# A change to a kernel

A Trainium2 kernel in Tile for eight cores. Each change is traced through the code before it is run; then its result is given, and at the end why.

## The inputs

From the reference program:

~~~python
D_MODEL = 1024
BATCH = 1
SEQ = 1024
DEPTH = 1
CHUNK = 64
N_META = 16
HEAD_DIM = 64
SB_HEADS = 8
SWA_HEADS = 8
SWA_KV_HEADS = 2
SWA_GROUP = SWA_HEADS // SWA_KV_HEADS
SB_WIDTH = SB_HEADS * HEAD_DIM
SWA_WIDTH = SWA_HEADS * HEAD_DIM
SWA_KV_WIDTH = SWA_KV_HEADS * HEAD_DIM
MIX_WIDTH = SB_WIDTH + SWA_WIDTH
IN_WIDTH = 3 * SB_WIDTH + SWA_WIDTH + 2 * SWA_KV_WIDTH
IN_SPLITS = (SB_WIDTH, 2 * SB_WIDTH, 3 * SB_WIDTH, 3 * SB_WIDTH + SWA_WIDTH,
             3 * SB_WIDTH + SWA_WIDTH + SWA_KV_WIDTH)
SB_BLOCK = 128
WINDOW = 128
WINDOW_CHUNKS = WINDOW // CHUNK
ROPE_THETA = 10000.0
PEER_HEADS = 8
PEER_N_KEYS = 128
PEER_N_EXPERTS = PEER_N_KEYS * PEER_N_KEYS
PEER_KEY_DIM = 128
PEER_HALF = PEER_KEY_DIM // 2
PEER_TOPK = 16
PEER_TOKEN_BLOCK = 128
RMS_EPS = 1e-6
kernel_name = 'hybrid_stickbreak_swa_sink_peer_block'
_drawn_inputs = setup_float32
def setup_float32(seed: int = 0) -> dict:
    key = jax.random.key(0)
    ks = jax.random.split(key, 16)
    f32 = jnp.float32
    nrm = lambda k, shape, s: jax.random.normal(k, shape, f32) * s
    return {
        'x': nrm(ks[0], (BATCH, SEQ, D_MODEL), 1.0),
        'meta_tokens': nrm(ks[1], (N_META, D_MODEL), 1.0),
        'ln_mix': 1.0 + nrm(ks[2], (DEPTH, D_MODEL), 0.02),
        'w_in': nrm(ks[3], (DEPTH, D_MODEL, IN_WIDTH), D_MODEL ** -0.5),
        'sb_out_norm': 1.0 + nrm(ks[4], (DEPTH, SB_WIDTH), 0.02),
        'swa_out_norm': 1.0 + nrm(ks[5], (DEPTH, SWA_WIDTH), 0.02),
        'sinks': nrm(ks[6], (DEPTH, SWA_HEADS), 0.5),
        'w_out': nrm(ks[7], (DEPTH, MIX_WIDTH, D_MODEL), MIX_WIDTH ** -0.5),
        'ln_ffn': 1.0 + nrm(ks[8], (DEPTH, D_MODEL), 0.02),
        'peer_query': nrm(ks[9], (DEPTH, D_MODEL, PEER_HEADS * PEER_KEY_DIM), D_MODEL ** -0.5),
        'peer_sub_keys': nrm(ks[10], (DEPTH, PEER_HEADS, 2, PEER_N_KEYS, PEER_HALF), PEER_HALF ** -0.5),
        'expert_u': nrm(ks[11], (DEPTH, PEER_N_EXPERTS, D_MODEL), D_MODEL ** -0.5),
        'expert_v': nrm(ks[12], (DEPTH, PEER_N_EXPERTS, D_MODEL), 0.1),
        'final_norm': 1.0 + nrm(ks[13], (D_MODEL,), 0.02),
    }
def setup_float32(seed=0):
    import zlib
    import numpy as np
    out = dict(_drawn_inputs(seed))
    spreads = {}
    factors = {'sb_out_norm': 17.387,
     'swa_out_norm': 16.875,
     'sinks': 8.0,
     'ln_ffn': 30.244,
     'final_norm': 7.559}
    for name, (base, spread) in spreads.items():
        noise = np.random.default_rng([zlib.crc32(name.encode()), seed]).standard_normal(out[name].shape)
        drawn = base * np.exp(spread * noise) if base else spread * noise
        out[name] = __import__('jax').numpy.asarray(drawn.astype(out[name].dtype))
    for name, factor in factors.items():
        out[name] = (out[name] * factor).astype(out[name].dtype)
    return out
def setup_inputs():
    return {k: jnp.asarray(v).astype(jnp.bfloat16) for k, v in setup_float32(0).items()}
~~~

## The kernel

This version passes the check below. Parts that the changes do not touch are left out, as marked.

~~~python
from contextlib import ExitStack
import numpy as np
import ml_dtypes
import concourse.bass as bass
from concourse import mybir
from concourse.kernels.custom_comms.mesh import (
    tile_mesh_allgather_device,
    tile_mesh_alltoall_device,
)
F32 = mybir.dt.float32
BF = mybir.dt.bfloat16
I32 = mybir.dt.int32
AF = mybir.ActivationFunctionType
ALU = mybir.AluOpType
AX = mybir.AxisListType
GROUPS = [list(range(8))]
NEG = -1e30
NTOK = 1152
EPS = 1e-6
def input_shard_spec():
    axes = ("core_a", "core_b", "hbm")
    return {"x": (None, axes, None), "expert_u": (None, axes, None), "expert_v": (None, axes, None)}
def _consts():
# ... lines 24 to 26 left out
    c["ident"] = np.eye(128).astype(bf)
    ge = (i[:, None] >= i[None, :]).astype(np.float32)
    c["tri"] = (-ge).astype(bf)
    c["negones"] = (-np.ones((128, 128))).astype(bf)
# ... lines 31 to 41 left out
    c["iota128"] = np.tile(np.arange(128, dtype=np.float32), (128, 1)).astype(bf)
    c["iota16"] = np.tile(np.arange(16, dtype=np.float32), (128, 1)).astype(bf)
    c["iotai"] = np.tile(np.arange(128, dtype=np.int32), (128, 1))
# ... lines 45 to 51 left out
    c["codes"] = np.tile(np.array(codes, dtype=np.int32), (128, 1))
# ... lines 53 to 61 left out
    c["sel16"] = sel16.reshape(128, 256).astype(bf)
    c["blk"] = (i[:, None] % 32 == i[None, :] % 32).astype(np.float32)
    c["blk16"] = (i[:64, None] // 4 == i[None, :64] // 4).astype(np.float32)
    pos = np.zeros(NTOK)
    pos[:1024] = 16 + np.arange(1024)
    pos[1024:1040] = np.arange(16)
    inv = 10000.0 ** (-np.arange(32) / 32)
    ang = np.concatenate([inv, inv, inv, inv])[:, None] * pos[None, :]
    sgn = np.where((i % 64) < 32, -1.0, 1.0)[:, None]
    qs = np.where(i < 64, 0.125, 1.0)[:, None]
    c["cost"] = (np.cos(ang) * qs).astype(np.float32)
    c["sint"] = (np.sin(ang) * sgn * qs).astype(np.float32)
    return c
def kernel(tc, ins, outs):
    with ExitStack() as region:
        _body(tc, ins, outs[0], region)
def _body(tc, ins, out, region):
    nc = tc.nc
    V, S, G, T = nc.vector, nc.scalar, nc.gpsimd, nc.tensor
    pid = nc.partition_id()
    kv = pid // 4
    C = _consts()
    with ExitStack() as top:
        const = top.enter_context(tc.sbuf_pool(name="const", bufs=1))
        persist = top.enter_context(tc.sbuf_pool(name="persist", bufs=1))
        ov = top.enter_context(tc.sbuf_pool(name="ov", bufs=1))
        un = top.enter_context(tc.sbuf_pool(name="un", bufs=1))
        ps = top.enter_context(tc.psum_pool(name="ps", bufs=1))
        ld = nc.sync.dma_start
        ET = mybir.EngineType
        def order(*engines):
            region.close()
            region.enter_context(tc.manual_schedule(engines=set(engines)))
        order(ET.PE, ET.DVE, ET.Activation, ET.Pool, ET.SP)
        def load_const(name, ld=ld):
            a = C[name]
            dt = {"float32": F32, "int32": I32}.get(str(a.dtype), BF)
            d = nc.inline_tensor(a, name="c_" + name)
            t = const.tile(list(a.shape), dt, name="k_" + name)
            ld(out=t[:], in_=d[:])
            return t
        def bank(shape, dt, name, tag):
            return ps.tile(shape, dt, name=name, tag=tag)
        UT = persist.tile([128, 8, 2048], BF, name="UT")
        unat = persist.tile([128, 16, 1024], BF, name="unat")
        act = unat[:].rearrange("p e (f r t) -> p e f r t", f=2, r=8)
        h4 = persist.tile([128, 3, 256], F32, name="h4")
        h4b = persist.tile([64, 2, 256], F32, name="h4b")
        gfin4 = persist.tile([128, 256], BF, name="gfin4")
        gfin4b = persist.tile([64, 256], BF, name="gfin4b")
        WQ = un.tile([128, 8, 1024], BF, name="WQ", offset=0)
        mhalf = persist.tile([128, 1], F32, name="mhalf")
        G.memset(mhalf[:], -0.5)
        def rstd(dst, ssq, n):
            V.tensor_scalar(dst, ssq, 1.0 / n, EPS, ALU.mult, ALU.add)
            return G.tensor_tensor(dst, dst, mhalf[0 : dst.shape[0], :].broadcast_to(list(dst.shape)), ALU.pow)
        mx = ExitStack()
        mp = mx.enter_context(tc.sbuf_pool(name="mix", bufs=1))
        ob_ = mx.enter_context(tc.sbuf_pool(name="ovb", bufs=1))
        epst = const.tile([128, 1], F32, name="epst")
        tbl2 = const.tile([128, 1], F32, name="tbl2")
        warm = mp.tile([128, 512], BF, name="warm")
        V.memset(warm[:], 0.0)
        V.memset(epst[:], EPS)
        tbl = mp.tile([128, 1], F32, name="tbl")
        def table(fn):
            S.activation(tbl[:], mhalf[:], fn)
        table(AF.Softplus)
        xown = ob_.tile([128, 1024], BF, name="xown", offset=15360)
        ld(out=xown[:], in_=ins["x"][0])
        gmix = ov.tile([128, 1024], BF, name="gmix", offset=0)
        nc.scalar.dma_start(out=gmix[:], in_=ins["ln_mix"][0].partition_broadcast(128))
        ident = load_const("ident", nc.scalar.dma_start)
        xm = ov.tile([16, 1024], BF, name="xm", offset=2048)
        nc.scalar.dma_start(out=xm[:], in_=ins["meta_tokens"][:, :])
        wt = ob_.tile([128, 8, 384], BF, name="wt", offset=0)
        wsrc = ins["w_in"][0].rearrange("(k p) c -> p k c", p=128)
        offs = [pid * 64, pid * 64 + 512, pid * 64 + 1536, kv * 64 + 2048, pid * 64 + 1024, kv * 64 + 2176]
        def load_w(n):
            ld(out=wt[:, :, 64 * n : 64 * n + 64], in_=wsrc[:, :, bass.ds(offs[n], 64)])
        for n in range(4):
            load_w(n)
        QA = mp.tile([128, 1024], BF, name="QA")
        KA = mp.tile([128, NTOK], BF, name="KA")
        QB = [mp.tile([128, 1024], BF, name=f"QB{n}") for n in range(2)]
        KB = mp.tile([128, NTOK], BF, name="KB")
        junk = ov.tile([128, 1024], BF, name="junk", offset=12288)
        vsb = mp.tile([128, 9, 128], BF, name="vsb")
        vpos = mp.tile([128, 9, 128], BF, name="vpos")
        vsbh = mp.tile([128, 8, 64], BF, name="vsbh")
        pp = [mp.tile([128, 256], BF, name=f"pp{n}") for n in range(3)]
        pT = [mp.tile([128, 384], BF, name=f"pT{n}") for n in range(3)]
        def spin(n, tag):
            pd = bank([128, 512], F32, "pd", tag)
            for _ in range(n):
                T.matmul(pd[:], warm[:, 0:128], warm[:], start=True, stop=True)
        ssq = mp.tile([128, 3], F32, name="ssq")
        r = mp.tile([128, 2], F32, name="r")
        xo = ov.tile([128, 1024], BF, name="xo", offset=10240)
        xom = ov.tile([16, 1024], BF, name="xom", offset=6144)
        hTo = mp.tile([128, 8, 128], BF, name="hTo")
        hT = [ov.tile([128, 8, 2, 128], BF, name=f"hT{f}", offset=20480 + 4096 * f) for f in range(4)]
        hTm = ov.tile([128, 8, 128], BF, name="hTm", offset=36864)
        G.memset(QA[64:128, :], 0.0)
        for t_ in (KA[64:128, :], KA[0:64, 1040:NTOK], QB[0][:], QB[1][:], hTm[:], vpos[:, 8, :]):
            V.memset(t_, 0.0)
        G.memset(KB[64:128, :], 0.0)
        hTf = [t_[:].rearrange("p r k t -> p r (k t)") for t_ in hT]
        gx = ExitStack()
        cc = gx.enter_context(tc.collective(replica_groups=GROUPS, shared_outs=hTf, sems=4))
        spin(10, "z0")
        S.activation(junk[:, 0:512], xown[:, 0:512], AF.Square, scale=1.0 / 32, accum_out=ssq[:, 0:1])
        V.scalar_tensor_tensor(junk[:, 512:1024], xown[:, 512:1024], 1.0 / 1024, xown[:, 512:1024], ALU.mult, ALU.mult, accum_out=ssq[:, 1:2])
        V.tensor_scalar(r[:, 0:1], ssq[:, 1:2], ssq[:, 0:1], EPS, ALU.add, ALU.add)
        G.tensor_tensor(r[:, 0:1], r[:, 0:1], mhalf[:], ALU.pow)
        S.activation(junk[0:16, :], xm[:], AF.Square, accum_out=ssq[0:16, 2:3])
        for f in range(4):
            ks = slice(256 * f, 256 * f + 256)
            V.scalar_tensor_tensor(xo[:, ks], xown[:, ks], r[:, 0:1], gmix[:, ks], ALU.mult, ALU.mult)
            pt = bank([128, 2, 128], BF, "pt", ("tp", "po", "sc", "u")[f])
            for k in range(2):
                T.transpose(pt[:, k, :], xo[:, 256 * f + 128 * k : 256 * f + 128 * k + 128], ident[:])
            S.copy(hTo[:, 2 * f : 2 * f + 2, :], pt[:])
            inc = cc.remote_dma_broadcast_einops(hTf[f], hTo[:, 2 * f : 2 * f + 2, :].rearrange("p k t -> p (k t)"), remote_sem=cc.sems[f], repeat="R p f -> S p R f")
            if f == 1:
                rstd(r[0:16, 1:2], ssq[0:16, 2:3], 1024)
        for f in range(4):
            cc.wait_inc(cc.sems[f], inc, acquire=[hTf[f]])
        gx.close()
        V.scalar_tensor_tensor(xom[:], xm[:], r[0:16, 1:2], gmix[0:16, :], ALU.mult, ALU.mult)
        G.memset(vsbh[0:64, 0, :], 0.0)
        for n in range(3):
            G.memset(pp[n][:, 144:256], 0.0)
            G.memset(pT[n][:, 0:256], 0.0)
        spin(4, "z0")
        gate = mp.tile([1, 2], BF, name="gate")
        ld(out=gate[:], in_=hT[0][0:1, 0, 0, 0:2])
        load_w(4)
        load_w(5)
        cost = ob_.tile([128, NTOK], F32, name="cost", offset=6144)
        sint = ob_.tile([128, NTOK], F32, name="sint", offset=10752)
        perm = load_const("perm")
        ld(out=cost[:], in_=nc.inline_tensor(C["cost"], name="c_cost")[:])
        ld(out=sint[:], in_=nc.inline_tensor(C["sint"], name="c_sint")[:])
        swamask = load_const("swamask")
        tri = load_const("tri")
        negones = load_const("negones")
        snk = const.tile([128, 1], BF, name="snk")
        goa = const.tile([128, 8], BF, name="goa")
        with nc.allow_non_contiguous_dma("small"):
            ld(out=snk[:], in_=ins["sinks"][0:1, bass.ds(pid, 1)].partition_broadcast(128).rearrange("p a b -> p (a b)"))
            ld(out=goa[0:64, :], in_=ins["sb_out_norm"][0].rearrange("(r p) -> p r", p=64))
            ld(out=goa[64:128, :], in_=ins["swa_out_norm"][0].rearrange("(r p) -> p r", p=64))
# ... lines 215 to 218 left out
        sub = mp.tile([128, 16, 64], BF, name="sub")
        PJ = {}
        def proj(kind, hb, f):
            if f == 0:
                PJ[kind, hb] = bank([128, 512], F32, "pj", {"a": ("oa0", "oa1"), "b": ("sc", "u")}[kind][hb])
            c = {"a": 0, "b": 128}[kind]
            for k in range(2):
                T.matmul(PJ[kind, hb][:], wt[:, 2 * f + k, c : c + 128], hT[f][:, 4 * hb : 4 * hb + 4, k, :], start=f == 0 and k == 0, stop=f == 3 and k == 1)
        def evac_a(hb):
            cs = slice(512 * hb, 512 * hb + 512)
            S.activation(QA[0:64, cs], PJ["a", hb][0:64, :], AF.Copy, scale=0.125)
            V.tensor_copy(KA[0:64, 512 * hb + 16 : 512 * hb + 528], PJ["a", hb][64:128, :])
        def rope1(lo, n, pj):
            raw = mp.tile([128, 512], BF, name="raw", tag="raw", bufs=2)
            V.tensor_copy(raw[:, 0:n], pj)
            t1 = mp.tile([128, 512], F32, name="t1", tag="t1", bufs=2)
            V.tensor_tensor(t1[:, 0:n], pj, cost[:, lo : lo + n], ALU.mult)
            return lo, n, raw, t1
        def rope2(lo, n, raw, t1):
            hi = lo + n
            pw = bank([128, 512], F32, "pw", "sc" if n == 16 else "oa0")
            T.matmul(pw[:, 0:n], perm[:], raw[:, 0:n], start=True, stop=True)
            t2 = mp.tile([128, 512], F32, name="t2", tag="t2", bufs=2)
            V.tensor_tensor(t2[:, 0:n], pw[:, 0:n], sint[:, lo:hi], ALU.mult)
            if lo != 512:
                rope_k(lo, n, t1, t2)
            return lo, n, t1, t2
        def rope_k(lo, n, t1, t2, a=0):
            G.tensor_tensor(KB[0:64, lo + a : lo + n], t1[64:128, a:n], t2[64:128, a:n], ALU.add)
        def rope3(lo, n, t1, t2, ms=(0, 1)):
            hi = lo + n
            if hi <= 1024:
                for m in ms:
                    d, x, y = [v.rearrange("p (i two c) -> p i two c", two=2, c=64)[:, :, m, :] for v in (QB[m][0:64, lo:hi], t1[0:64, 0:n], t2[0:64, 0:n])]
                    V.tensor_tensor(d, x, y, ALU.add)
        def proj_v(hb, b):
            if b == 0:
                PJ["v", hb] = bank([128, 4, 128], F32, "pv", ("po", "oa1")[hb])
            for k in range(8):
                T.matmul(PJ["v", hb][:, b, :], hT[k // 2][:, 4 * hb + b, k % 2, :], wt[:, k, 256:384], start=k == 0, stop=k == 7)
        def evac_v(hb):
            V.tensor_copy(vsb[:, 4 * hb : 4 * hb + 4, :], PJ["v", hb][:])
            ld(out=vpos[16:128, 4 * hb : 4 * hb + 4, :], in_=vsb[0:112, 4 * hb : 4 * hb + 4, :])
            ld(out=vpos[0:16, 4 * hb + 1 : 4 * hb + 5, :], in_=vsb[112:128, 4 * hb : 4 * hb + 4, :])
            n1 = 4 - hb
            G.tensor_copy(vsbh[0:64, 4 * hb + 1 : 4 * hb + 1 + n1, :], vsb[64:128, 4 * hb : 4 * hb + n1, 64:128])
            G.tensor_copy(vsbh[64:128, 4 * hb : 4 * hb + 4, :], vsb[0:64, 4 * hb : 4 * hb + 4, 64:128])
        def zmat(zt, j, lo, hi, last):
            T.matmul(zt[:, lo % 512 : lo % 512 + hi - lo], KA[:, 128 * j : 128 * j + 128], QA[:, lo:hi], start=True, stop=last)
        def first(j):
            return max(0, 128 * j - 16)
        def causal(j, tile, off, lo, hi):
            hi = min(hi, 128 * j + 112)
            if lo < hi:
                ap = tile[:, lo - off : hi - off]
                G.affine_select(ap, ap, [[1, hi - lo]], ALU.is_gt, 0.0, base=lo + 16 - 128 * j, channel_multiplier=-1)
        SP = {}
        TS = {}
        spo = 0
        for j in range(9):
            c0 = first(j)
            SP[j] = (ov.tile([128, 1024 - c0], BF, name=f"sp{j}", offset=spo), c0)
            spo += 2 * (1024 - c0)
            if 1 <= j < 8:
                TS[j] = (ov.tile([128, 1024 - c0], BF, name=f"ts{j}", offset=spo), c0)
# ... lines 284 to 286 left out
        def part(tt, lo, hi):
            return tt[0][:, lo - tt[1] : hi - tt[1]]
        nz = [0]
        def zbank():
            nz[0] += 1
            return bank([128, 512], F32, "zt", ("z0", "z1")[nz[0] % 2])
        def span(hb, j):
            return max(first(j), 512 * hb), 512 * hb + 512
        def soft(hb, j):
            lo, hi = span(hb, j)
            zt = zbank()
            zmat(zt, j, lo, hi, True)
            S.activation(part(SP[j], lo, hi), zt[:, lo % 512 : lo % 512 + hi - lo], AF.Softplus)
            causal(j, SP[j][0], SP[j][1], lo, hi)
        def suffix(hb, j):
            lo, hi = span(hb, j)
            c1 = min(hi, max(lo, first(j + 1)))
            if c1 > lo:
                V.tensor_copy(part(TS[j], lo, c1), part(SP[j], lo, c1))
            if c1 < hi:
                V.tensor_tensor(part(TS[j], c1, hi), part(SP[j], c1, hi), part(TS[j + 1], c1, hi), ALU.add)
        pm = bank([128, 3, 128], F32, "pm", "tp")
        def proj_m(n):
            for k in range(8):
                if n < 2:
                    T.matmul(pm[:, n, 0:16], wt[:, k, 128 * n : 128 * n + 128], hTm[:, k, 0:16], start=k == 0, stop=k == 7)
                else:
                    T.matmul(pm[:, 2, :], hTm[:, k, :], wt[:, k, 256:384], start=k == 0, stop=k == 7)
        proj("a", 0, 0)
# ... lines 316 to 353 left out
        soft(1, 4)
        rope3(*rope2(*b0))
        suffix(0, 2)
        suffix(0, 1)
        proj_v(0, 1)
        soft(1, 3)
        b1 = rope1(512, 512, PJ["b", 1][:])
        proj_v(0, 2)
        soft(1, 2)
# ... lines 363 to 371 left out
        suffix(1, 4)
        V.tensor_copy(vsb[:, 8, :], pm[:, 2, :])
        V.tensor_copy(vpos[0:16, 0, :], pm[0:16, 2, :])
        sinkf = const.tile([128, 1], F32, name="sinkf")
        V.tensor_copy(sinkf[:], snk[:])
        b1 = rope2(*b1)
        proj_v(1, 0)
        table(AF.Exp)
        WO = ov.tile([128, 8, 1024], BF, name="WO", offset=38912)
        wov = ins["w_out"][0].rearrange("(s r p) c -> s p r c", s=2, p=64)
        gffn = ob_.tile([128, 1024], BF, name="gffn", offset=12288)
# ... lines 383 to 385 left out
        goaf = const.tile([128, 8], F32, name="goaf")
        SK = ov.tile([128, 8, 256], BF, name="SK", offset=16384)
        osend = mp.tile([128, 8, 128], BF, name="osend")
        nmx = mp.tile([128, 8], F32, name="nmx")
        den = mp.tile([128, 8], F32, name="den")
        es = mp.tile([128, 8], F32, name="es")
        po = bank([128, 8, 64], F32, "po", "po")
        def swa_s(i):
            sc = bank([128, 512], F32, "sc", ("sc", "u")[i % 2])
            cols = slice(128 * i, 128 * i + 128)
            if i == 0:
                T.matmul(sc[:, 0:128], ident[:], swamask[:, 0:128], start=True, stop=False)
                T.matmul(sc[:, 64:128], QB[0][:, cols], KB[:, 0:64], start=False, stop=False)
            else:
                T.matmul(sc[:, 0:128], QB[0][:, cols], KB[:, 128 * i - 64 : 128 * i + 64], start=True, stop=False)
            T.matmul(sc[:, 0:128], QB[1][:, cols], KB[:, cols], start=False, stop=True)
            T.matmul(sc[:, 128:144], QB[0][:, cols], KB[:, 1024:1040], start=True, stop=False)
            T.matmul(sc[:, 128:144], QB[1][:, cols], KB[:, 1024:1040], start=False, stop=True)
            mxr = mp.tile([128, 1], F32, name="mxr", tag="mxr", bufs=2)
            V.tensor_reduce(mxr[:], sc[:, 0:144], AX.X, ALU.max)
            V.tensor_scalar(nmx[:, i : i + 1], mxr[:], sinkf[:], -1.0, ALU.max, ALU.mult)
            S.activation(pp[i % 3][:, 0:144], sc[:, 0:144], AF.Exp, bias=nmx[:, i : i + 1], accum_out=den[:, i : i + 1])
        def swa_t(i):
            ptp = bank([128, 2, 128], BF, "ptp", "tp")
            for w in range(2):
                T.transpose(ptp[:, w, :], pp[i % 3][:, 128 * w : 128 * w + 128], ident[:])
            V.tensor_copy(pT[i % 3][:].rearrange("p (s w) -> p s w", s=2)[:, :, 0:64], ptp[:, 0, :].rearrange("p (s w) -> p s w", s=2))
            V.tensor_copy(pT[i % 3][:, 256:384], ptp[:, 1, :])
        def swa_p(i):
            t = pT[i % 3]
            T.matmul(po[:, i, :], t[:, 0:128], vsbh[:, i, :], start=True, stop=False)
            T.matmul(po[:, i, :], t[:, 128:256], vsb[:, i, 64:128], start=False, stop=False)
            T.matmul(po[:, i, :], t[:, 256:384], vsb[:, 8, 64:128], start=False, stop=True)
        ob = mp.tile([128, 8, 64], BF, name="ob")
        def swa_end0():
            S.activation(es[:], nmx[:], AF.Exp, bias=sinkf[:])
            V.tensor_tensor(den[:], den[:], es[:], ALU.add)
            V.reciprocal(den[:], den[:])
        def swa_norm():
            V.tensor_tensor(ob[:], po[:], den[:].unsqueeze(2).broadcast_to([128, 8, 64]), ALU.mult)
        def swa_end1():
            obT = bank([64, 1024], BF, "obT", "tp")
            for i in range(8):
                T.transpose(obT[:, 128 * i : 128 * i + 128], ob[:, i, :], ident[:])
            V.tensor_copy(osend[64:128, :, :], obT[:].rearrange("p (s t) -> p s t", s=8))
        oa = {}
        def w_scores(hb, j):
            lo, hi = span(hb, j)
            zt = zbank()
            zmat(zt, j, lo, hi, False)
            c1 = max(lo, first(j + 1))
            T.matmul(zt[:, lo % 512 : lo % 512 + hi - lo], tri[:], part(SP[j], lo, hi), start=False, stop=j == 8 or c1 >= hi)
            if j < 8 and c1 < hi:
                T.matmul(zt[:, c1 % 512 : c1 % 512 + hi - c1], negones[:], part(TS[j + 1], c1, hi), start=False, stop=True)
            w = mp.tile([128, 512], BF, name="w", tag="w", bufs=4)
            S.activation(w[:, 0 : hi - lo], zt[:, lo % 512 : lo % 512 + hi - lo], AF.Exp)
            causal(j, w, lo, lo, hi)
            return hb, j, lo, hi, w
        def w_values(hb, j, lo, hi, w):
            if hb not in oa:
                oa[hb] = bank([128, 512], F32, f"oa{hb}", f"oa{hb}")
            T.matmul(oa[hb][:, lo % 512 : lo % 512 + hi - lo], vpos[:, j, :], w[:, 0 : hi - lo], start=j == 3 * hb, stop=j == 4 - 4 * hb)
            if j == 4 - 4 * hb:
                osl = osend[0:64, 4 * hb : 4 * hb + 4, :]
                src = oa[hb][0:64, :].rearrange("p (s t) -> p s t", s=4)
                S.copy(osl, src)
        def gain_wo(m):
            V.tensor_scalar(WO[:, m, :], WO[:, m, :], goaf[:, m : m + 1], None, ALU.mult)
        orecv = ob_.tile([128, 8, 128], BF, name="orecv", offset=8192)
        cc = gx.enter_context(tc.collective(replica_groups=GROUPS, shared_outs=[orecv[:]], sems=1))
        work = [(0, 0), (0, 1), (0, 2), (1, 3), (0, 3), (1, 4), (0, 4)] + [(1, j) for j in (2, 5, 1, 6, 7, 8, 0)]
        pend = []
        for n, (hb, j) in enumerate(work):
            pend.append(w_scores(hb, j))
            if n < 3:
                proj_v(1, n + 1)
            if 0 <= n - 3 < 8:
                swa_t(n - 3)
            if n < 8:
                swa_s(n)
            if 0 <= n - 4 < 8:
                swa_p(n - 4)
            if n == 2:
                evac_v(1)
                ld(out=WO[64:128, :, :], in_=wov[1])
                ld(out=unat[:, 8:12, :], in_=usrc[2])
                ld(out=unat[:, 12:14, :], in_=usrc[3][:, 0:2, :])
            if n in (1, 2):
                rope3(*b1, ms=(n - 1,))
            if 3 <= n < 6:
                suffix(1, 6 - n)
            if n == 0:
                rope_k(512, 256, *b1[2:])
            if n == 1:
                rope_k(512, 512, *b1[2:], a=256)
            if n == 8:
                V.tensor_copy(goaf[:], goa[:])
            if n == 9:
                swa_end0()
            if n == 11:
                swa_norm()
            if n >= 10:
                gain_wo(n - 10)
            if len(pend) > 2:
                w_values(*pend.pop(0))
        swa_end1()
        w_values(*pend[0])
        w_values(*pend[1])
        for m in range(4, 8):
            gain_wo(m)
        for par in range(2):
            G.memset(SK[64 * par : 64 * par + 64, :, 128 - 128 * par : 256 - 128 * par], 0.0)
        gate2 = mp.tile([2, 2], BF, name="gate2")
        ld(out=gate2[:], in_=osend[63:65, 7, 126:128])
        ld(out=unat[:, 14:16, :], in_=usrc[3][:, 2:4, :])
# ... lines 501 to 503 left out
        xall = [ov.tile([128, 8, 8, 64], BF, name=f"xall{f}", offset=8192 * f) for f in range(2)]
# ... lines 505 to 517 left out
        def sk_t(par):
            pt = bank([64, 8, 128], BF, "pt", ("u", "sc")[par])
            for hh in range(8):
                T.transpose(pt[:, hh, :], sub[:, 2 * hh + par, :], ident[:])
            S.copy(SK[64 * par : 64 * par + 64, :, 128 * par : 128 * par + 128], pt[:])
        def u_mm(e, tag=None):
            pt = bank([128, 8, 128], BF, "pt", tag or ("tp", "u")[e % 2])
            for k in range(8):
                T.transpose(pt[:, k, :], unat[:, e, 128 * k : 128 * k + 128], ident[:])
            return e, pt
        def u_ev(x, eng):
            e, pt = x
            (V.tensor_copy if eng else S.copy)(UT[:, :, 128 * e : 128 * e + 128], pt[:])
        sk_t(0)
        sk_t(1)
# ... lines 533 to 535 left out
        sqo = ob_.tile([128, 8, 128], BF, name="sqo", offset=6144)
        S.activation(sqo[:], orecv[:], AF.Square)
        junk2 = ov.tile([128, 1024], BF, name="junk2", offset=20480)
        pst = bank([128, 2], F32, "pst", "po")
        r2 = mp.tile([128, 2], F32, name="r2")
        ssh = mp.tile([128, 3], F32, name="ssh")
        hg = ob_.tile([128, 1024], F32, name="hg", offset=0)
        h = mp.tile([128, 1024], F32, name="h")
        for nh, (c0, c1) in enumerate(((0, 512), (512, 768), (768, 1024))):
# ... lines 545 to 547 left out
            for rr in range(8):
                T.matmul(pa[:, 0:n], orecv[0:64, rr, :], WO[0:64, rr, ns], start=rr == 0, stop=rr == 7)
                T.matmul(pb[:, 0:n], orecv[64:128, rr, :], WO[64:128, rr, ns], start=rr == 0, stop=rr == 7)
                if nh == 0 and rr == 4:
                    for r3 in range(8):
                        T.matmul(pst[:], sqo[:, r3, :], halfsel[:], start=r3 == 0, stop=r3 == 7)
                    rstd(r2[:], pst[:], 512)
            V.scalar_tensor_tensor(h[:, ns], pa[:, 0:n], r2[:, 0:1], xown[:, ns], ALU.mult, ALU.add)
            V.scalar_tensor_tensor(h[:, ns], pb[:, 0:n], r2[:, 1:2], h[:, ns], ALU.mult, ALU.add)
            S.activation(junk2[:, ns], h[:, ns], AF.Square, scale=1.0 / 32, accum_out=ssh[:, nh : nh + 1])
            if nh == 2:
                V.tensor_scalar(ssh[:, 0:1], ssh[:, 0:1], ssh[:, 1:2], EPS, ALU.add, ALU.add)
            (V if nh == 2 else G).tensor_tensor(hg[:, ns], h[:, ns], gffn[:, ns], ALU.mult)
        late = [u_mm(3 + n, t) for n, t in enumerate(("tp", "po", "z0", "oa0", "z1", "oa1", "u"))]
        rh = mp.tile([128, 1], F32, name="rh")
        V.tensor_tensor(rh[:], ssh[:, 0:1], ssh[:, 2:3], ALU.add)
        G.tensor_tensor(rh[:], rh[:], mhalf[:], ALU.pow)
        u_ev(late[0], 1)
        u_ev(late[1], 0)
        u_ev(late[6], 0)
        xn = ob_.tile([128, 1024], BF, name="xn", offset=4096)
        V.tensor_scalar(xn[:, 0:512], hg[:, 0:512], rh[:], None, ALU.mult)
        V.tensor_scalar(xn[:, 512:1024], hg[:, 512:1024], rh[:], None, ALU.mult)
        for c in range(4):
            cs = slice(256 * c, 256 * c + 256)
# ... lines 573 to 576 left out
        xnT = ov.tile([128, 2, 8, 64], BF, name="xnT", offset=36864)
        for half in range(2):
            pt = bank([128, 4, 128], BF, "pt", ("sc", "po")[half])
            for k in range(4):
                T.transpose(pt[:, k, :], xn[:, 512 * half + 128 * k : 512 * half + 128 * k + 128], ident[:])
            dst, src = xnT[:, :, 4 * half : 4 * half + 4, :], pt[:].rearrange("p k (f t) -> p f k t", f=2)
            (S.copy if half else V.tensor_copy)(dst, src)
        table(AF.Gelu)
        late += [u_mm(10, "tp"), u_mm(11, "u")]
        for x in late[2:5]:
# ... lines 587 to 596 left out
        VE = fp.tile([128, 16, 1024], BF, name="VE")
        grecv = {}
        for q in range(4):
            grecv[q] = ov.tile([128, 8, 16, 32], BF, name=f"grecv{q}", offset=(38912, 47104, 20480, 28672)[q])
# ... lines 601 to 604 left out
        qT = fp.tile([128, 8, 128], BF, name="qT")
        for hh in range(0, 8, 4):
            pq = bank([128, 4, 128], F32, "pq", ("sc", "po")[hh // 4])
            for i in range(4):
                for k in range(8):
# ... lines 610 to 613 left out
        def fbank():
            nf[0] += 1
            return bank([128, 512], F32, "pf", ("z0", "z1", "oa0", "oa1")[nf[0] % 4])
        def unit(n):
            f, e = divmod(n, 16)
            pf = fbank()
            for k in range(8):
                T.matmul(pf[:], UT[:, k, 128 * e : 128 * e + 128], xall[f][:, :, k, :], start=k == 0, stop=k == 7)
            S.activation(act[:, e, f], pf[:].rearrange("p (r t) -> p r t", r=8), AF.Gelu)
        s = ro.tile([128, 16, 128], F32, name="s", offset=0)
        top16 = fp.tile([128, 16, 16], F32, name="top16")
        pscs = {}
        def score(hh):
            psc = pscs[hh] = bank([128, 4, 128], F32, "psc", ("tp", "u", "po", "sc")[hh // 2])
            for i in range(2):
                T.matmul(psc[:, 2 * i : 2 * i + 2, :], qT[:, hh + i, :], SK[:, hh + i, :], start=True, stop=True)
        def tagged(hh):
            V.scalar_tensor_tensor(
                s[:, 2 * hh : 2 * hh + 4, :].bitcast(I32), pscs[hh][:].bitcast(I32), -128,
                iotai[:].unsqueeze(1).broadcast_to([128, 4, 128]), ALU.bitwise_and, ALU.bitwise_or,
            )
        def top(ls):
            for l in ls:
                s2 = fp.tile([128, 128], F32, name="s2", tag="s2", bufs=2)
                V.max(top16[:, l, 0:8], s[:, l, :])
                V.match_replace(s2[:], top16[:, l, 0:8], s[:, l, :], -3e38)
                V.max(top16[:, l, 8:16], s2[:])
# ... lines 641 to 654 left out
        ti = fp.tile([128, 16, 16], I32, name="ti")
        V.tensor_single_scalar(ti[:], top16[:].bitcast(I32), 127, ALU.bitwise_and)
        tib = fp.tile([128, 2, 8, 16], BF, name="tib")
        V.tensor_copy(tib[:].rearrange("p q h a -> p h q a"), ti[:].rearrange("p (h q) a -> p h q a", q=2))
        tv = top16[:].rearrange("p (h q) a -> p h q a", q=2)
        cand = fp.tile([128, 8, 50], F32, name="cand")
        o = 0
        for a in range(5):
            nb = 16 // (a + 1)
            V.tensor_tensor(cand[:, :, o : o + nb], tv[:, :, 1, 0:nb], tv[:, :, 0, a : a + 1].broadcast_to([128, 8, nb]), ALU.add)
            o += nb
        for a in range(5, 8):
            V.tensor_tensor(cand[:, :, o : o + 2], tv[:, :, 1, 0:2], tv[:, :, 0, a : a + 1].broadcast_to([128, 8, 2]), ALU.add)
            o += 2
        V.tensor_tensor(cand[:, :, 42:50], tv[:, :, 0, 8:16], tv[:, :, 1, 0:1].broadcast_to([128, 8, 8]), ALU.add)
        V.scalar_tensor_tensor(
            cand[:].bitcast(I32), cand[:].bitcast(I32), -256, codes[:].unsqueeze(1).broadcast_to([128, 8, 50]), ALU.bitwise_and, ALU.bitwise_or
        )
        tc16 = fp.tile([128, 8, 16], F32, name="tc16")
        for hh in range(8):
            c2 = fp.tile([128, 50], F32, name="c2", tag="c2", bufs=2)
# ... lines 676 to 678 left out
        ge = fp.tile([128, 8, 16], F32, name="ge")
        V.tensor_tensor(ge[:], tc16[:], tc16[:, :, 0:1].broadcast_to([128, 8, 16]), ALU.subtract)
        ci = fp.tile([128, 2, 128], I32, name="ci")
# ... lines 682 to 684 left out
        cb = fp.tile([128, 2, 128], BF, name="cb")
        V.tensor_copy(cb[:], ci[:])
        planes = ro.tile([128, 16, 2, 128], BF, name="planes", offset=8192)
        for a in range(16):
            V.scalar_tensor_tensor(
                planes[:, a].rearrange("p q (h k) -> p (q h) k", h=8), cb[:].rearrange("p q (h k) -> p (q h) k", h=8), float(a),
                tib[:, :, :, a].rearrange("p q h -> p (q h)").unsqueeze(2).broadcast_to([128, 16, 16]), ALU.is_equal, ALU.mult,
            )
        gs = fp.tile([128, 8], F32, name="gs")
        geb = fp.tile([128, 8, 16], BF, name="geb")
        def softmax():
            S.activation(ge[:], ge[:], AF.Exp)
            for w in (8, 4, 2):
                V.tensor_tensor(planes[:, 0:w], planes[:, 0:w], planes[:, w : 2 * w], ALU.add)
            V.tensor_reduce(gs[:], ge[:], AX.X, ALU.add)
            V.reciprocal(gs[:], gs[:])
            V.tensor_tensor(geb[:], ge[:], gs[:].unsqueeze(2).broadcast_to([128, 8, 16]), ALU.mult)
        dup = fp.tile([128, 128, 2], BF, name="dup")
        i2g = fp.tile([128, 2, 128], F32, name="i2g")
        def coords():
            pT3 = bank([128, 3, 128], F32, "pT3", "u")
            for q in range(2):
                for a in range(2):
                    T.matmul(pT3[:, q, :], planes[:, a, q, :], ident[:], start=a == 0, stop=a == 1)
            T.matmul(pT3[:, 2, :], geb[:].rearrange("p h k -> p (h k)"), ident[:], start=True, stop=True)
            for n in range(2):
                V.tensor_copy(dup[:, :, n], pT3[:, 0, :])
            V.tensor_copy(i2g[:], pT3[:, 1:3, :])
        gsend, AT, BT = {}, {}, {}
        def prep(gi):
# ... lines 715 to 717 left out
            if u == 0:
                gsend[q] = un.tile([128, 8, 16, 32], BF, name=f"gsend{q}", offset=8192 * (q % 2))
                AT[q] = ro.tile([128, 32, 128], BF, name=f"A{q}", offset=8192 * (q % 2))
# ... lines 721 to 726 left out
            B = BT[gi] = fp.tile([128, 4, 128], BF, name="B", tag="B", bufs=3)
            for w in range(4):
                V.tensor_scalar(B[:, w, :], iota128[:], i2g[:, 0, t + w : t + w + 1], i2g[:, 1, t + w : t + w + 1], ALU.is_equal, ALU.mult)
        def gate(gi):
            q, u = divmod(gi, 8)
            pg = bank([128, 4, 128], F32, "pg", ("sc", "po", "tp")[gi % 3])
            for w in range(4):
                T.matmul(pg[:, w, :], BT[gi][:, w, :], AT[q][:, 4 * u + w, :], start=True, stop=True)
            S.copy(gsend[q][:].rearrange("p s i t -> p t (s i)")[:, 4 * u : 4 * u + 4, :], pg[:])
            prep(gi + 3)
            if u == 7:
                tile_mesh_alltoall_device(
                    tc, grecv[q][:].rearrange("p s i t -> p s (i t)"), gsend[q][:].rearrange("p s i t -> p s (i t)"), replica_groups=GROUPS
                )
# ... lines 741 to 756 left out
        fin = un.tile([128, 2, 8, 256], BF, name="fin", offset=0)
        prec = {}
        coefs = {}
        def coef(q, m):
            f, o = q // 2, 32 * (q % 2) + 16 * m
            c = coefs[q, m] = fp.tile([128, 16, 8, 16], BF, name="coef", tag="coef", bufs=3)
            V.tensor_tensor(
                c[:].rearrange("p i r a -> p r i a"), grecv[q][:, :, :, 16 * m : 16 * m + 16],
                act[:, :, f, :, o : o + 16].rearrange("p i r a -> p r i a"), ALU.mult,
            )
        def second(q, m, hooks={}, split=False):
            pt = fp.tile([128, 1024], BF, name="part", tag="part", bufs=3)
            if q < 3:
                prec[q, m] = fp.tile([128, 1024], BF, name="prec", tag="prec", bufs=4)
            c = coefs.pop((q, m))
            for nh, (c0, c1) in enumerate(((0, 512), (512, 768), (768, 1024)) if split else ((0, 512), (512, 1024))):
                ns = slice(c0, c1)
                pf = fbank()
# ... lines 775 to 778 left out
                if nh == 0 and (q, m) != (3, 1):
                    coef(q + m, 1 - m)
                (S.copy if nh else V.tensor_copy)(pt[:, ns], pf[:, 0 : c1 - c0])
                if split:
                    send((0, 1, 6)[nh], prec[q, m][:, ns], pt[:, ns], rearrange="R (S a) n -> S (R a) n")
# ... lines 784 to 788 left out
        h4s = ov.tile([128, 2, 256], BF, name="h4s", offset=36864)
        G.tensor_copy(h4s[0:64], h4b[:])
        G.tensor_tensor(h4s[64:128], h4b[:], h4s[0:64], ALU.subtract)
        id2 = ov.tile([128, 64], BF, name="id2", offset=37888)
        for half in (slice(0, 64), slice(64, 128)):
            G.tensor_copy(id2[half, :], ident[half, half])
        def send(slot, dst, src, **kw):
            inc = cc.remote_dma_broadcast_einops(dst, src, remote_sem=cc.sems[slot], **kw)
            cc.wait_inc(cc.sems[slot], inc, acquire=[dst])
        def final_a(key, prd, pairs, hh, gg, np_):
            for dst, w, src, first, last in pairs:
                T.matmul(dst, w, src, start=first, stop=last)
            y = fp.tile([np_, 256], F32, name="y", tag="y", bufs=1)
            jy = fp.tile([np_, 256], BF, name="jy", tag="jy", bufs=1)
            ssy = fp.tile([np_, 1], F32, name="ssy", tag="ssy", bufs=2)
            V.tensor_tensor(y[:], prd, hh, ALU.add)
            S.activation(jy[:], y[:], AF.Square, accum_out=ssy[:])
            fs[key] = ssy, y, gg
        def final_b(key, pss, bk, dst, np_, out_, slot):
            ssy, y, gg = fs[key]
            yg = fp.tile([np_, 256], F32, name="yg", tag="yg", bufs=1)
            yo = fp.tile([np_, 256], BF, name="yo", tag="yo", bufs=2)
            ry = fp.tile([np_, 1], F32, name="ry", tag="ry", bufs=2)
            T.matmul(pss, bk, ssy[:], start=True, stop=True)
            rstd(ry[:], pss, 1024)
            V.tensor_tensor(yg[:], y[:], gg, ALU.mult)
            V.tensor_scalar(yo[:], yg[:], ry[:], None, ALU.mult)
            if slot is None:
                tile_mesh_allgather_device(tc, dst, yo[:], "R p n -> S p R n", replica_groups=GROUPS)
            else:
                send(slot, dst, yo[:], repeat="R p n -> S p R n")
            for o_, i_ in out_:
                ld(out=o_, in_=i_)
        def fa(q):
            prd = bank([128, 256], F32, "prd", ("sc", "tp")[q % 2])
            pairs = [(prd[32 * c : 32 * c + 32, :], sel[:, 32 * m : 32 * m + 32], prec[q, m][:, 256 * c : 256 * c + 256], m == 0, m == 1) for c in range(4) for m in range(2)]
            final_a(q, prd[:], pairs, h4[:, q, :], gfin4[:], 128)
        def fb(q):
            pss = bank([128, 1], F32, "pss", ("po", "u")[q % 2])
            o4 = out[0].rearrange("(r q a) (c n) -> q c a r n", r=8, q=4, c=4)
            final_b(q, pss[:], blk[:], fin[:, q % 2], 128, [(o4[q, c], fin[32 * c : 32 * c + 32, q % 2]) for c in range(4)], 2 if q == 2 else None)
        def fa16(m):
            prd = bank([128, 256], F32, "prd", ("sc", "tp")[m])
            T.matmul(prd[0:64, :], id2[:], h4s[:, m, :], start=True, stop=False)
            for c in range(4):
                if m and c == 3:
                    fb16(0)
                T.matmul(prd[0:64, :], sel16[:, 64 * c : 64 * c + 64], prec[3, m][:, 256 * c : 256 * c + 256], start=False, stop=c == 3)
            jy = fp.tile([128, 256], BF, name="jy16", tag="jy", bufs=1)[0:64, :]
            ssy = fp.tile([64, 1], F32, name="ssy16", tag="ssy16", bufs=2)
            S.activation(jy, prd[0:64, :], AF.Square, accum_out=ssy[:])
            if m:
                fc16(0)
            yg = fp.tile([128, 256], F32, name="yg16", tag=("y", "yg")[m], bufs=1)[0:64, :]
            V.tensor_tensor(yg, prd[0:64, :], gfin4b[:], ALU.mult)
            fs[3, m] = ssy, yg
        def fb16(m):
            pss = bank([128, 1], F32, "pss", ("po", "u")[m])
            o4 = out[0].rearrange("(r g a) (c n) -> g (a c) r n", r=8, g=8, c=4)
            ry = fp.tile([64, 1], F32, name="ry16", tag="ry16", bufs=2)
            T.matmul(pss[0:64, :], blk16[:], fs[3, m][0][:], start=True, stop=True)
            S.activation(ry[:], pss[0:64, :], AF.Sqrt, scale=1.0 / 1024, bias=epst[0:64, :])
            V.reciprocal(ry[:], ry[:])
            fs[3, m] = ry, fs[3, m][1], o4
        def fc16(m):
            ry, yg, o4 = fs[3, m]
            yo = fp.tile([64, 256], BF, name="yo16", tag="yo16", bufs=2)
            V.tensor_scalar(yo[:], yg, ry[:], None, ALU.mult)
            send(3 + m, finb[:, m], yo[:], repeat="R p n -> S p R n")
            ld(out=o4[6 + m], in_=finb[:, m])
        finb = un.tile([64, 2, 8, 256], BF, name="finb", offset=8192)
        S.activation(tbl2[:], epst[:], AF.Sqrt)
        coef(0, 0)
        second(0, 0)
# ... lines 863 to 866 left out
        for m in range(2):
            prec[3, m] = fp.tile([128, 1024], BF, name="prec", tag="prec", bufs=4)
        tail = [prec[3, 1][:, 0:512], prec[3, 1][:, 512:768], fin[:, 0], finb[:, 0], finb[:, 1], prec[3, 0][:], prec[3, 1][:, 768:1024]]
        cc = gx.enter_context(tc.collective(replica_groups=GROUPS, shared_outs=tail, sems=7))
        second(3, 0, {(1, 0): lambda: fa(2), (1, 9): lambda: fb(2)})
        second(3, 1, split=True)
        fa16(0)
        fa16(1)
# ... lines 875 to 879 left out
~~~

## The check

Each version is built for the chip and then run in the instruction-level simulator with its race detector on. The run must end, and the outputs must be finite and agree with the reference within bounds. A version can fail by a data race, a semaphore race, a deadlock, NaN or inf, wrong values, a read of memory that it has not written, or a refusal by the build. The simulator fills memory that was never written with NaN and refuses most reads of bytes that still belong to an earlier tile. Tile gives a tile its slot at its first write; tiles of one tag take their slots in the order in which the code first writes them, while other ready work may be reordered; a deadlock over slots is found when the kernel is built.

## Change 1, to the kernel above

~~~diff
--- before.py
+++ after.py
@@ -121,12 +121,12 @@
         epst = const.tile([128, 1], F32, name="epst")
         tbl2 = const.tile([128, 1], F32, name="tbl2")
         warm = mp.tile([128, 512], BF, name="warm")
+        V.memset(epst[:], EPS)
         V.memset(warm[:], 0.0)
-        V.memset(epst[:], EPS)
         tbl = mp.tile([128, 1], F32, name="tbl")
         def table(fn):
-            S.activation(tbl[:], mhalf[:], fn)
-        table(AF.Softplus)
+            S.activation(tbl[:], epst[:], fn)
+        table(AF.Sqrt)
         xown = ob_.tile([128, 1024], BF, name="xown", offset=15360)
         ld(out=xown[:], in_=ins["x"][0])
         gmix = ov.tile([128, 1024], BF, name="gmix", offset=0)
@@ -150,7 +150,7 @@
         vpos = mp.tile([128, 9, 128], BF, name="vpos")
         vsbh = mp.tile([128, 8, 64], BF, name="vsbh")
         pp = [mp.tile([128, 256], BF, name=f"pp{n}") for n in range(3)]
-        pT = [mp.tile([128, 384], BF, name=f"pT{n}") for n in range(3)]
+        pT = [mp.tile([128, 768], BF, name=f"pT{n}") for n in range(3)]
         def spin(n, tag):
             pd = bank([128, 512], F32, "pd", tag)
             for _ in range(n):
@@ -170,14 +170,20 @@
         gx = ExitStack()
         cc = gx.enter_context(tc.collective(replica_groups=GROUPS, shared_outs=hTf, sems=4))
         spin(10, "z0")
-        S.activation(junk[:, 0:512], xown[:, 0:512], AF.Square, scale=1.0 / 32, accum_out=ssq[:, 0:1])
-        V.scalar_tensor_tensor(junk[:, 512:1024], xown[:, 512:1024], 1.0 / 1024, xown[:, 512:1024], ALU.mult, ALU.mult, accum_out=ssq[:, 1:2])
-        V.tensor_scalar(r[:, 0:1], ssq[:, 1:2], ssq[:, 0:1], EPS, ALU.add, ALU.add)
-        G.tensor_tensor(r[:, 0:1], r[:, 0:1], mhalf[:], ALU.pow)
+        xg = ov.tile([128, 256], F32, name="xg", offset=14336)
+        S.activation(junk[:, 0:448], xown[:, 0:448], AF.Square, scale=1.0 / 32, accum_out=ssq[:, 0:1])
+        S.activation(ssq[:, 0:1], ssq[:, 0:1], AF.Identity, bias=epst[:])
+        V.scalar_tensor_tensor(junk[:, 448:1024], xown[:, 448:1024], 1.0 / 1024, xown[:, 448:1024], ALU.mult, ALU.mult, accum_out=ssq[:, 1:2])
+        S.activation(r[:, 0:1], ssq[:, 1:2], AF.Sqrt, bias=ssq[:, 0:1])
+        V.tensor_tensor(xg[:], xown[:, 0:256], gmix[:, 0:256], ALU.mult)
+        V.reciprocal(r[:, 0:1], r[:, 0:1])
         S.activation(junk[0:16, :], xm[:], AF.Square, accum_out=ssq[0:16, 2:3])
         for f in range(4):
             ks = slice(256 * f, 256 * f + 256)
-            V.scalar_tensor_tensor(xo[:, ks], xown[:, ks], r[:, 0:1], gmix[:, ks], ALU.mult, ALU.mult)
+            if f == 0:
+                V.tensor_scalar(xo[:, ks], xg[:], r[:, 0:1], None, ALU.mult)
+            else:
+                V.scalar_tensor_tensor(xo[:, ks], xown[:, ks], r[:, 0:1], gmix[:, ks], ALU.mult, ALU.mult)
             pt = bank([128, 2, 128], BF, "pt", ("tp", "po", "sc", "u")[f])
             for k in range(2):
                 T.transpose(pt[:, k, :], xo[:, 256 * f + 128 * k : 256 * f + 128 * k + 128], ident[:])
@@ -185,6 +191,7 @@
             inc = cc.remote_dma_broadcast_einops(hTf[f], hTo[:, 2 * f : 2 * f + 2, :].rearrange("p k t -> p (k t)"), remote_sem=cc.sems[f], repeat="R p f -> S p R f")
             if f == 1:
                 rstd(r[0:16, 1:2], ssq[0:16, 2:3], 1024)
+        table(AF.Softplus)
         for f in range(4):
             cc.wait_inc(cc.sems[f], inc, acquire=[hTf[f]])
         gx.close()
@@ -409,13 +416,14 @@
             ptp = bank([128, 2, 128], BF, "ptp", "tp")
             for w in range(2):
                 T.transpose(ptp[:, w, :], pp[i % 3][:, 128 * w : 128 * w + 128], ident[:])
-            V.tensor_copy(pT[i % 3][:].rearrange("p (s w) -> p s w", s=2)[:, :, 0:64], ptp[:, 0, :].rearrange("p (s w) -> p s w", s=2))
-            V.tensor_copy(pT[i % 3][:, 256:384], ptp[:, 1, :])
+            dst = pT[i % 3][:, 0:768].rearrange("p (w x) -> p w x", w=2)
+            dst = dst.rearrange("p w (s c) -> p w s c", s=2)[:, :, :, 0:64]
+            V.tensor_copy(dst, ptp[:].rearrange("p w (s c) -> p w s c", s=2))
         def swa_p(i):
             t = pT[i % 3]
             T.matmul(po[:, i, :], t[:, 0:128], vsbh[:, i, :], start=True, stop=False)
             T.matmul(po[:, i, :], t[:, 128:256], vsb[:, i, 64:128], start=False, stop=False)
-            T.matmul(po[:, i, :], t[:, 256:384], vsb[:, 8, 64:128], start=False, stop=True)
+            T.matmul(po[:, i, :], t[:, 384:768].rearrange("p (s c) -> p s c", s=2)[:, :, 0:64], vsb[:, 8, 64:128], start=False, stop=True)
         ob = mp.tile([128, 8, 64], BF, name="ob")
         def swa_end0():
             S.activation(es[:], nmx[:], AF.Exp, bias=sinkf[:])
@@ -461,6 +469,8 @@
                 proj_v(1, n + 1)
             if 0 <= n - 3 < 8:
                 swa_t(n - 3)
+            if n == 3:
+                rope3(*b1, ms=(1,))
             if n < 8:
                 swa_s(n)
             if 0 <= n - 4 < 8:
@@ -470,8 +480,8 @@
                 ld(out=WO[64:128, :, :], in_=wov[1])
                 ld(out=unat[:, 8:12, :], in_=usrc[2])
                 ld(out=unat[:, 12:14, :], in_=usrc[3][:, 0:2, :])
-            if n in (1, 2):
-                rope3(*b1, ms=(n - 1,))
+            if n == 1:
+                rope3(*b1, ms=(0,))
             if 3 <= n < 6:
                 suffix(1, 6 - n)
             if n == 0:
~~~

### Trace

1. The diff, in order.
   - `V.memset(epst[:], EPS)` moves ahead of the `warm` memset.
   - `table` reads `epst` instead of `mhalf`; the first table is Sqrt.
   - `pT` grows from 384 to 768 BF columns, three tiles.
   - New `xg`, [128,256] F32, pool `ov`, offset 14336. The statistic splits at column 448, gains an Identity and a Sqrt on ScalarE and a VectorE reciprocal, and loses the GpSimd pow. `xo` for f=0 comes from `xg`.
   - `table(AF.Softplus)` moves after the send loop.
   - `swa_t` uses one copy for both transposes; the third matmul of `swa_p` reads a strided stationary operand.
   - `rope3` with m=1 moves from n=2 to n=3, before `swa_s(3)`.

2. Is `epst` written before `table(AF.Sqrt)`? The memset on VectorE precedes the call in the code, so Tile records a cross-engine dependency. Sqrt of 1e-6 is about 1e-3, where `mhalf` would have given a NaN. Later `table(AF.Exp)` and `table(AF.Gelu)` read the same persistent constant, and nothing consumes `tbl`. It closes there.

3. Where does `xg` lie? 256 x 4 = 1024 bytes, so 14336 to 15360. Its neighbours in `ov`: `gmix` 0–2048, `xm` 2048–4096, `xom` 6144–8192, `xo` 10240–12288, `junk` 12288–14336, `hT` from 20480. None of them overlaps `xg`. The `SP`/`TS` tiles do come later: their printed widths sum to 4736 and 3696 columns, 16864 bytes if the left-out lines advance `spo` alike, so they cover `xg`. Their first writes follow `soft`, which needs projections of `hT`, which need sends made from `xo`, which needs `xg`. The only reader of `xg` is the f=0 scale, so its release precedes those writes without a cycle.

4. Is the statistic right? ScalarE sums (x/32)^2 over columns 0–447 into `ssq[:,0:1]`; VectorE sums x*x/1024 over 448–1023 into `ssq[:,1:2]`. 448 + 576 = 1024 columns, each once. Identity with bias `epst` adds EPS in place. Then Sqrt of `ssq[:,1:2]` with bias `ssq[:,0:1]` gives sqrt(mean + EPS), and the reciprocal gives the former pow(-0.5). The Trainium skill's ScalarE page says that ACTIVATE applies the bias before the function and takes a per-partition pointer, which is what both new instructions use.

5. Could ScalarE read its own accumulator stale? The VectorE page warns that an accumulator output used by the next ScalarE op can be read stale without a semaphore. Here the chain is accumulate, Identity on the same column, then Sqrt with that column as bias. All three accesses go through the tracked tile `ssq`, and Tile emits the waits for read-after-write on one engine as well. No critical section surrounds them.

6. Queue order, first trip. ScalarE: Square, Identity, Sqrt (waits for VectorE's sum), Square of `xm`, copies. VectorE: sum, `xg`, reciprocal (waits for Sqrt), `xo` f=0. Sqrt needs nothing after VectorE's sum, so there is no loop. `junk[0:16, :]` is rewritten by the `xm` Square after both earlier writers, as tracked writes. `rstd(r[0:16, 1:2], ...)` at f=1 uses the other column of `r`. The removed GpSimd pow had no reader besides `r[:,0:1]`, now fed by the reciprocal.

7. f=0 gives (x*g)*r in F32, rounded to BF once; f=1..3 give (x*r)*g. These agree to rounding. The sends and `inc` are untouched, and `table(AF.Softplus)` touches only `tbl` and `epst`, before the waits on `cc.sems`. Its earlier position mattered only for table loading.

8. Layout of `pT`. The view splits 768 into w=2 of 384, then s=2 of 192, keeping 0:64. Writes: w=0 lands at 0–63 and 192–255; w=1 at 384–447 and 576–639. The source `ptp` [128,2,128] is read as [128,2,2,64], equal in shape. `G.memset(pT[n][:, 0:256], 0.0)` still zeroes 64–191, which the copy never touches. So `t[:,0:128]` is the first half and zeros, and `t[:,128:256]` zeros and the second half, exactly as before.

9. Does the third matmul read unwritten bytes? `t[:,384:768]` as (s c), columns 0:64, gives 384–447 and 576–639: precisely the w=1 writes. 256–383, 448–575 and 640–767 stay unwritten and unread. The 128 stationary columns keep query order 0–127, so the output [128,64] is unchanged. Trips i=0, 4 and 7 use pT[0], pT[1], pT[1]; reuse is tracked against the earlier matmul.

10. Is a stationary operand of shape [128,2,64] legal? Dim 0 still steps one partition, and the later dims step 192 and 1 element within the row. The SBUF page reports stationary bf16 operands with a multi-row-step later dim read along the partition as written, so multi-dim weights are supported. The TensorE page's fast-load column range concerns the step between columns; here it is 1 within each run. How the builder treats the break between runs is not stated, so a little doubt stays.

11. The moved `rope3`. b1 has lo=512, n=512, so m=1 writes alternate 64-column blocks of QB[1][0:64, 512:1024]. The first reader is `swa_s(4)`, columns 512–639, at n=4. n=3 executes `rope3` before `swa_s(3)`, whose columns are 384–511. So writer precedes reader. b1's `t1`/`t2` slots must survive to n=3: no printed `rope1` or `rope2` follows `b1 = rope2(*b1)`, and `rope_k` at n=0 and 1 only reads. VectorE at n=3 runs the `swa_t(0)` copy, then the add, then the reduce; none waits on a later one.

12. Space: `pT` grows by 3 x 768 = 2304 bytes per partition. The large printed tiles are persist about 71.7 KB, `un` 16384, `ov` 55296, `ovb` 17408, and `mix` about 49.6 KB including the growth, near 210.4 KB before the constants. The usable figure is about 208 KiB by the SBUF page, about 212,800 bytes. Constants and several tiles sit in left-out lines, so the total cannot be formed; the margin looks thin, and this is the chief doubt.

13. Weighing. Values, orders, slots and semaphores close on printed lines. The riskiest new access is the strided read of `pT` columns 384–447 and 576–639, closed by the combined copy into the same columns. A space refusal remains possible but is not shown. The forecast is that the version passes.

Verdict before the run: it passes the check (chance of passing: 68 in 100).

### Result

The version was refused by the build.

~~~text
AssertionError: matmul: the stationary operand (lhsT) lowers to [[768, 128], [192, 2], [1, 64]], which must be a [K, M] pattern with exactly one free dimension (got 3 dims including the partition dim); slice or rearrange lhsT so its free dims merge (the compiler back end: "RHS AP can only have one free dimension")
~~~

## Trying a fix

The message prints the stationary operand as [[768, 128], [192, 2], [1, 64]]: the row pitch of `pT` with 128 partitions, then two free dims. That is the third matmul of `swa_p`, whose new view of `t[:, 384:768]` reads 384–447 and 576–639. One free dim would need 64 columns at step 1 to be followed by a step of 64; the step is 192, so they do not merge. Step 10 doubted this very form, then let it pass. The combined copy forces the gap, because both transposes share its `s` step. The repair tried here gives every matmul of `swa_p` one contiguous run of 128 stationary columns and keeps the single copy. With an `s` step of 128 and a `w` step of 256, each transpose has its halves beside one zero block of 64 columns. The windows 0:128, 64:192, 256:384 and 320:448 then hold one half and zeros each. The other two stationary reads of `swa_p` are plain slices and only the second must move.

~~~diff
--- before.py
+++ after.py
@@ -151,5 +151,5 @@
         vsbh = mp.tile([128, 8, 64], BF, name="vsbh")
         pp = [mp.tile([128, 256], BF, name=f"pp{n}") for n in range(3)]
-        pT = [mp.tile([128, 768], BF, name=f"pT{n}") for n in range(3)]
+        pT = [mp.tile([128, 512], BF, name=f"pT{n}") for n in range(3)]
         def spin(n, tag):
             pd = bank([128, 512], F32, "pd", tag)
@@ -200,5 +200,5 @@
         for n in range(3):
             G.memset(pp[n][:, 144:256], 0.0)
-            G.memset(pT[n][:, 0:256], 0.0)
+            G.memset(pT[n][:], 0.0)
         spin(4, "z0")
         gate = mp.tile([1, 2], BF, name="gate")
@@ -417,12 +417,12 @@
             for w in range(2):
                 T.transpose(ptp[:, w, :], pp[i % 3][:, 128 * w : 128 * w + 128], ident[:])
-            dst = pT[i % 3][:, 0:768].rearrange("p (w x) -> p w x", w=2)
-            dst = dst.rearrange("p w (s c) -> p w s c", s=2)[:, :, :, 0:64]
+            dst = pT[i % 3][:].rearrange("p (w s c) -> p w s c", w=2, s=2)[:, :, :, 0:64]
             V.tensor_copy(dst, ptp[:].rearrange("p w (s c) -> p w s c", s=2))
         def swa_p(i):
             t = pT[i % 3]
             T.matmul(po[:, i, :], t[:, 0:128], vsbh[:, i, :], start=True, stop=False)
-            T.matmul(po[:, i, :], t[:, 128:256], vsb[:, i, 64:128], start=False, stop=False)
-            T.matmul(po[:, i, :], t[:, 384:768].rearrange("p (s c) -> p s c", s=2)[:, :, 0:64], vsb[:, 8, 64:128], start=False, stop=True)
+            T.matmul(po[:, i, :], t[:, 64:192], vsb[:, i, 64:128], start=False, stop=False)
+            T.matmul(po[:, i, :], t[:, 256:384], vsb[:, 8, 64:128], start=False, stop=False)
+            T.matmul(po[:, i, :], t[:, 320:448], vsb[:, 8, 64:128], start=False, stop=True)
         ob = mp.tile([128, 8, 64], BF, name="ob")
         def swa_end0():
~~~

The copy writes 0–63, 128–191, 256–319 and 384–447; the memset zeroes 64–127 and 320–383, which no copy touches. Each stationary operand is now one run of 128 columns, and the zero halves add nothing to `po`. Each trip gains one accumulating matmul in the same group. The three tiles take 1536 bytes per partition less than in the failing version. The build stopped before the rest of the kernel was judged, so a second fault, space among them, may still show. Chance of passing: 83 in 100.

The patched version passed the check.

The run confirms that contiguous stationary windows satisfy the build and that the new space total and values pass; the patched version was not run on a chip. It cures the fault and keeps the single copy. It costs a little: one more matmul per trip, a `G.memset` over all 512 columns, and a `pT` of 512 columns where the kernel had 384. Another cure would be two copies, the second filling 128 adjacent columns, but it would take back the single copy that the change introduced.

## Why change 1 failed

The deciding rule comes from the build's message: the stationary operand may have exactly one free dimension. Being written in full and read in the right order does not satisfy it. Before the change these lines were safe because the second transpose had its own copy into `pT[i % 3][:, 256:384]`, and the third matmul read that plain slice.

On a chip. The build refuses this version, so no program exists and nothing reaches a chip.

The trace in hindsight. Step 10 failed. It asked the right question, then wrote "so multi-dim weights are supported" from the SBUF page's report that stationary operands with a later dim step read along the partition. For stationary operands that passage reports a later step of one row, not the "multi-row-step" that step 10 names. It is about where a later dim's step lands; it does not say that this builder accepts two free dims in `lhsT`. It left "a little doubt" on how the builder treats the break between runs, which is where the refusal fell. Step 13 then called that strided read closed by the combined copy, but the copy shows only that the bytes are written, not that the builder takes the pattern.

In the printed code every other stationary operand has, or can merge to, one free dim, among them `geb[:].rearrange("p h k -> p (h k)")`, which merges its dims outright; that is a hint, not the rule.

Step 12 named space as the chief doubt. The patched version has a narrower `pT` than the change gave it, so its pass does not test that total; the message is about the operand alone.

To carry over. When a matmul's stationary slice becomes a strided or rearranged view, write out its [step, count] pairs and check that all free dims merge into one (outer step equals inner step times inner count). Legal addressing along a partition does not show that the builder takes the pattern.
